# A change to a kernel

A Trainium2 kernel in raw Bass. Each change is traced through the code before it is run; then its result is given, and at the end why.

## The inputs

From the reference program:

~~~python
D_MODEL = 1024
BATCH = 1
SEQ = 256
DEPTH = 4
N_MIXERS = 3
EPS = 1e-6
D_FF = 2816
CONV_WIDTH = 3
MLA_HEADS = 16
Q_LORA = 256
KV_LORA = 128
QK_NOPE = 64
QK_ROPE = 32
QK_HEAD = QK_NOPE + QK_ROPE
V_HEAD = 64
ROPE_THETA = 10000.0
Q_BLOCK = 128
SG_WIDTH = D_MODEL
SG_GROUPS = 8
SG_CHUNK = 128
N_A = (DEPTH + 2) // 3
N_B = (DEPTH + 1) // 3
N_C = DEPTH // 3
DEPTH_2 = 2
PLE_DIM = 256
NORM_EPS = 1e-6
NEG_INF = -1e30
NUM_BUCKETS = 32
MAX_DISTANCE = 128
A_HEADS = 4
A_HEAD_DIM = 64
A_QBLOCK = 128
B_HEADS = 8
B_GROUPS = 2
B_REP = B_HEADS // B_GROUPS
B_HEAD_DIM = 64
B_CMP_LEN = 32
B_CMP_STRIDE = 16
B_CMP_HIDDEN = 256
B_SEL_BLOCK = 64
B_SEL_TOPK = 16
B_WINDOW = 512
B_QBLOCK = 64
B_SEL_FORCE = 1e6
C_HEADS = 8
C_GROUPS = 2
C_REP = C_HEADS // C_GROUPS
C_HEAD_DIM = 64
C_WINDOW = 128
C_QBLOCK = 128
A_WIDTH = A_HEADS * 2 * A_HEAD_DIM
B_WIDTH = B_HEADS * B_HEAD_DIM
B_KV = B_GROUPS * B_HEAD_DIM
C_WIDTH = C_HEADS * C_HEAD_DIM
C_KV = C_GROUPS * C_HEAD_DIM
def setup_inputs(seed=0):
    out = dict(first_inputs(seed))
    for name, value in second_inputs(seed + 1).items():
        if name != "x":
            out[name + "_2"] = value
    return out
def setup_inputs(seed=0):
    import zlib
    import numpy as np
    out = dict(_drawn_inputs(seed))
    spreads = {}
    factors = {'mla_q_norm': 6.178,
     'mla_kv_norm': 4.372,
     'mla_q_gain': 6.528,
     'mla_k_gain': 6.615,
     'sg_v_norm': 11.225,
     'diff_subln_2': 15.92,
     'nsa_cmp_pos_2': 17.116,
     'swa_sinks_2': 70.241,
     'sg_b': 3.834}
    for name, (base, spread) in spreads.items():
        noise = np.random.default_rng([zlib.crc32(name.encode()), seed]).standard_normal(out[name].shape)
        drawn = base * np.exp(spread * noise) if base else spread * noise
        out[name] = jnp.asarray(drawn.astype(out[name].dtype))
    for name, factor in factors.items():
        out[name] = (out[name] * factor).astype(out[name].dtype)
    return out
~~~

## The kernel

This version passes the check below. Parts that the changes do not touch are left out, as marked.

~~~python
from contextlib import ExitStack
import numpy as np
import concourse.bass as bass
from concourse import mybir
ALU = mybir.AluOpType
ACT = mybir.ActivationFunctionType
AX = mybir.AxisListType
F32 = mybir.dt.float32
F32R = mybir.dt.float32r
I32 = mybir.dt.int32
P = 128
TOK = 256
NT = TOK // P
# ... lines 14 to 16 left out
EPS = 1e-6
TILE = 2048
RING = 3
# ... lines 20 to 29 left out
QL, KVL, ROPE, NOPE, VH, QKH, MH = 256, 128, 32, 64, 64, 96, 16
# ... lines 31 to 54 left out
        self.n, self.turn, self.rate, self.before = {}, None, {}, {}
    def next(self, sem, k=1):
        self.n[sem.name] = self.n.get(sem.name, 0) + k
        v = self.n[sem.name]
        if self.turn is not None:
            v = self.turn * self.rate[sem.name] + v
        return v
    def enter(self, turn, rate):
        self.turn, self.rate, self.before = turn, {s.name: r for s, r in rate}, dict(self.n)
# ... lines 64 to 81 left out
def build(nc, A, out, plan=None):
    plan = plan or full_plan()
    with ExitStack() as ctx:
# ... lines 85 to 88 left out
        raw = [sb(f"raw{i}", [P, TILE]) for i in range(RING)]
        w_hi = [sb(f"w_hi{i}", [P, TILE], F32R) for i in range(RING)]
        w_lo = [sb(f"w_lo{i}", [P, TILE], F32R) for i in range(RING)]
# ... lines 92 to 105 left out
        ss = sb("ss", [P, 8])
        nwt = sb("nwt", [P, 64])
        nwv = sb("nwv", [P, 64])
        rstd = sb("rstd", [P, 8])
        half_rstd = rstd[:, NT:2 * NT]
# ... lines 111 to 127 left out
        Q = carve(0, NT, MH, QKH)
        KV = carve(3072, NT, MH, NOPE + VH)
        KF = carve(7168, NT, MH, QKH)
        k_squares = xn[:].rearrange("p t n -> p (t n)").rearrange("p (t h d) -> p t h d", t=NT, h=MH)
        kpe_tmp = carve(15500, 4, NT, 16)
        latent = carve(10240, NT, QL + KVL + ROPE)
        cn = carve(11072, NT, QL + KVL)
        kpe = carve(11840, NT, ROPE)
        rtmp = carve(11904, 4, NT * MH, 16)
        headT = [carve(13952 + 512 * i, 512) for i in range(2)]
        units_buf = sb("units", [P, DEEP, 384])
        S = [units_buf[:, i, :] for i in range(DEEP)]
        q_squares = [v.rearrange("p (h d) -> p h d", h=MH)
                     for v in (units_buf[:].rearrange("p a b -> p (a b)"), carve(13952, MH * QKH))]
# ... lines 142 to 145 left out
        ssh = sb("ssh", [P, 64])
        qscale = sb("qscale", [P, NT * MH])
        rsh = sb("rsh", [P, 64])
# ... lines 149 to 191 left out
        acc = [ctx.enter_context(nc.psum_tensor(f"acc{i}", [P, 512], F32)) for i in range(4)]
        up = [ctx.enter_context(nc.psum_tensor(f"up{i}", [P, 512], F32)) for i in range(4)]
        kv_banks = [up[2], up[3], acc[2], acc[3]]
        q_banks = [acc[0], acc[1], up[2], up[3], acc[2], acc[3], up[0], up[1]]
        landed = [sem(f"landed{i}") for i in range(RING)]
# ... lines 197 to 202 left out
        tile_used = sem("tile_used")
# ... lines 204 to 212 left out
        rs_ready = sem("rs_ready")
# ... lines 214 to 230 left out
        group_done = sem("group_done")
        kv_copied = sem("kv_copied")
        wa_done, ssq_ready = sem("wa_done"), sem("ssq_ready")
        q_squared, kpe_ready, krs_ready, kf_ready = sem("q_squared"), sem("kpe_ready"), sem("krs_ready"), sem("kf_ready")
# ... lines 235 to 311 left out
        def tiles_of(s):
# ... lines 313 to 332 left out
            if s[0] == "mla":
                wa, wq, wkv, wo = A["mla_w_a"][0], A["mla_w_uq"][0], A["mla_w_ukv"][0], A["mla_w_o"][0]
                t = [cols_tile(wa[512 * h:512 * h + 512, :], 4, 0, QL + KVL + ROPE) for h in range(2)]
# ... lines 336 to 345 left out
            if s[0] == "mix":
# ... lines 347 to 358 left out
                for name in ("g0", "g1", "g2", "ck", "b0", "b1", "g3", "g4", "g5", "b2", "b3", "b4", "b5"):
                    if name == "ck":
                        t += [cols_tile(w, KD, W_CKV, P)]
                        continue
# ... lines 363 to 438 left out
        def _(sp):
# ... lines 440 to 446 left out
            sp.dma_start(g_rows[G_MISC:G_MISC + 1, 0:QL], A["mla_q_norm"]).then_inc(gain_in, 16)
            sp.dma_start(g_rows[G_MISC:G_MISC + 1, QL:QL + KVL], A["mla_kv_norm"]).then_inc(gain_in, 16)
            sp.dma_start(g_rows[G_MISC:G_MISC + 1, QL + KVL:QL + KVL + 256],
                          A["diff_subln_2"].rearrange("(o i) d -> o (i d)", o=1)).then_inc(gain_in, 16)
            def slot_free(n):
                if n >= RING:
                    sp.wait_ge(lo_ready, seen.next(lo_ready))
            def load(n, t):
                slot_free(n)
                nk, ncol, parts = t
                dst = tview(raw[n % RING], nk, ncol)
                for cols, src in parts:
                    rows, cols = cols if isinstance(cols, tuple) else (slice(None), cols)
                    sp.dma_start(dst[rows, :, cols], src).then_inc(landed[n % RING], 16)
# ... lines 461 to 472 left out
        def _(act):
# ... lines 474 to 479 left out
            def split_hi(n):
                if n >= n_tiles:
                    return
                act.wait_ge(landed[n % RING], seen.next(landed[n % RING], 16 * parts_of.get(n, 1)))
                c = used_cols[n]
                nc.scalar.activation(w_hi[n % RING][:, 0:c], raw[n % RING][:, 0:c], ACT.Copy).then_inc(hi_ready, 1)
            def consumed(n):
                act.wait_ge(tile_used, seen.next(tile_used))
                split_hi(n + RING)
# ... lines 489 to 498 left out
            def settle():
                if owed:
                    act.wait_ge(acc_done, seen.next(acc_done, QUARTERS))
                    split_hi(owed.pop() + RING)
# ... lines 503 to 506 left out
            def mean_squares():
                for t in range(NT):
                    for h in range(2):
                        cols = slice(512 * h, 512 * h + 512)
                        act.wait_ge(x_ready, seen.next(x_ready))
                        nc.scalar.activation(xn[:, t, cols], x[:, t, cols], ACT.Square, scale=float(D) ** -0.5,
                                             accum_out=ss[:, 2 * t + h:2 * t + h + 1]).then_inc(ss_ready, 1)
# ... lines 514 to 520 left out
            def norm_xs(row):
                for t in range(NT):
                    act.wait_ge(x_ready, seen.next(x_ready, 2))
                    nc.scalar.activation(xn[:, t, :], x[:, t, :], ACT.Square, scale=float(D) ** -0.5,
                                         accum_out=ss[:, t:t + 1]).then_inc(ss_ready, 1)
                    if t == 0:
                        arrive()
                        if starting[0]:
                            split_hi(0)
# ... lines 530 to 537 left out
                    if t == 0:
                        arrive()
                        if starting[0]:
                            split_hi(1)
                if starting[0]:
                    split_hi(2)
# ... lines 544 to 549 left out
            def ffn(s, n0):
                n = n0
                def gated(c, width):
                    if c == 0:
                        act.wait_ge(rs_ready, seen.next(rs_ready))
                    else:
                        act.wait_ge(ff_prodded, seen.next(ff_prodded))
                    for t in range(NT):
                        last = nc.scalar.activation(ff_gate[:, t, 0:width], up[t][:, 0:width], ACT.Silu,
                                                    scale=rstd[:, t:t + 1])
# ... lines 560 to 584 left out
            def conv(s, n0):
                def gate_copied():
                    for t in range(NT):
                        last = nc.scalar.activation(ff_gate[:, t, :], up[t][:], ACT.Copy, scale=rstd[:, t:t + 1])
# ... lines 589 to 593 left out
                act.wait_ge(rs_ready, seen.next(rs_ready))
# ... lines 595 to 600 left out
                act.wait_ge(tile_used, seen.next(tile_used))
                act.wait_ge(z_ready, seen.next(z_ready))
                gate_copied()
                split_hi(n0 + 6 + RING)
# ... lines 605 to 610 left out
                act.wait_ge(tile_used, seen.next(tile_used))
                quarter_hi(3)
                act.wait_ge(z_ready, seen.next(z_ready))
                split_hi(n0 + 13 + RING)
                late.append(n0 + 14)
                owed.append(n0 + 15)
            def exp_unit(u, widths=((1, 0, 256), (0, 256, 384)), sink=None):
                b = u % DEEP
                act.wait_ge(nmax_ready, seen.next(nmax_ready))
                for i, lo, hi in widths:
                    last = nc.scalar.activation(S[b][:, lo:hi], S[b][:, lo:hi], ACT.Exp, bias=nmax[b][:, i:i + 1],
                                                scale=-1.0, accum_out=esum[b][:, i:i + 1])
# ... lines 623 to 629 left out
            def mla(s, n0):
                def latent_squares(t):
                    junk = latent[:, t, 0:QL + KVL]
                    nc.scalar.activation(junk[:, 0:QL], up[t][:, 0:QL], ACT.Square, accum_out=ssh[:, 2 * t:2 * t + 1])
                    nc.scalar.activation(junk[:, QL:], up[t][:, QL:QL + KVL], ACT.Square, scale=float(QL / KVL) ** 0.5,
                                         accum_out=ssh[:, 2 * t + 1:2 * t + 2]).then_inc(ssq_ready, 1)
                def latent_hi(t):
                    act.wait_ge(xT_ready, seen.next(xT_ready))
                    for k in range(3):
                        last = nc.scalar.activation(xT_hi[:, k, t * P:(t + 1) * P], acc[t][:, k * P:(k + 1) * P], ACT.Copy,
                                                    scale=gains[:, k, G_MISC:G_MISC + 1])
                    last.then_inc(xhi_ready, 1)
                def keys_values(t):
                    for g in range(4):
                        if (t, g) != (1, 3):
                            act.wait_ge(group_done, seen.next(group_done))
                        else:
                            act.wait_ge(tile_used, seen.next(tile_used))
                        ps = kv_banks[g][:].rearrange("p (h d) -> p h d", h=4)
                        nc.scalar.activation(KV[:, t, 4 * g:4 * g + 4, :], ps, ACT.Copy)
                        nc.scalar.activation(k_squares[:, t, 4 * g:4 * g + 4, :], ps[:, :, 0:NOPE],
                                             ACT.Square).then_inc(kv_copied, 1)
                act.wait_ge(wa_done, seen.next(wa_done))
                latent_squares(0)
                consumed(n0)
                act.wait_ge(tile_used, seen.next(tile_used))
# ... lines 656 to 663 stand in the diff
                for t in range(NT):
                    nc.scalar.activation(latent[:, t, QL + KVL:], up[t][:, QL + KVL:QL + KVL + ROPE], ACT.Copy,
                                         scale=rstd[:, t:t + 1])
# ... lines 667 to 684 stand in the diff
                                         ACT.Copy).then_inc(ohi_ready, 1)
                for i in range(1, MH + 7):
                    if i - 1 < MH:
                        exp_unit(i - 1)
                    if 0 <= i - 4 < MH:
                        copy_turned(i - 4)
                    if 0 <= i - 6 < MH and (i - 6) % 2:
                        o_hi((i - 6) // 2)
                for j in range(2):
                    consumed(n0 + 5 + j)
                late.append(n0 + 7)
                owed.append(n0 + 8)
            def sg(s, n0, bank0):
                for g in range(2):
                    consumed(n0 + 2 * g)
                    consumed(n0 + 2 * g + 1)
                    for t in range(NT):
                        last = nc.scalar.activation(xn[:, t, 512 * g:512 * g + 512],
                                                    up[(bank0 + 2 * g + t) % 4][:], ACT.Gelu_apprx_tanh)
                    last.then_inc(v_ready, 1)
# ... lines 705 to 713 left out
            def tables(part):
# ... lines 715 to 721 left out
                nc.scalar.activation(ssh[:, 4:8], ssh[:, 0:4], ACT.Exp).then_inc(tab_act, 1)
            def mix(s, n0):
                act.wait_ge(rs_ready, seen.next(rs_ready))
# ... lines 725 to 727 left out
                def dense(name, part):
                    done = tile_end(name, part)
                    if done is not None:
                        act.wait_ge(tile_used, seen.next(tile_used))
# ... lines 732 to 735 left out
                def refill():
                    while used:
                        split_hi(used.pop(0) + RING)
# ... lines 739 to 758 left out
                for j in range(STEPS):
# ... lines 760 to 779 left out
                    if 4 <= j <= 7:
                        h = j - 4
                        act.wait_ge(ya_copied, seen.next(ya_copied))
                        for t in range(NT):
                            last = nc.scalar.activation(ya_junk[:, 2 * h + t, :], YA[:, t, P * h:P * h + P],
                                                        ACT.Square, accum_out=ssh[:, 4 * t + h:4 * t + h + 1])
# ... lines 786 to 806 left out
            def ple(s, n0, bank0):
# ... lines 808 to 810 left out
                act.wait_ge(rs_ready, seen.next(rs_ready))
                for c in range(2):
# ... lines 813 to 816 left out
                    for t, dst in enumerate((gate, prod)):
                        last = nc.scalar.activation(dst[:], up[(bank0 + 4 * c + t) % 4][:], ACT.Sigmoid,
                                                    scale=rstd[:, t:t + 1])
# ... lines 820 to 846 left out
        def _(dve):
            seen = Seen()
            def step(ins):
                ins.then_inc(dve_step, 1)
                dve.wait_ge(dve_step, seen.next(dve_step))
            def split_lo(n):
                if n >= n_tiles:
                    return
                dve.wait_ge(hi_ready, seen.next(hi_ready))
                c = used_cols[n]
                nc.vector.tensor_tensor(w_lo[n % RING][:, 0:c], raw[n % RING][:, 0:c], w_hi[n % RING][:, 0:c].bitcast(F32),
                                        ALU.subtract).then_inc(lo_ready, 1)
            def consumed(n):
                dve.wait_ge(tile_used, seen.next(tile_used))
                split_lo(n + RING)
            def rsqrt(y, v):
                t = nwt[:, 0:y.shape[1]]
                step(nc.vector.tensor_single_scalar(t.bitcast(I32), v.bitcast(I32), 1, ALU.logical_shift_right))
                step(nc.vector.tensor_scalar(y.bitcast(I32), t.bitcast(I32), -1.0, RSQRT_MAGIC, ALU.mult, ALU.add))
                step(nc.vector.tensor_tensor(t, y, y, ALU.mult))
                step(nc.vector.tensor_tensor(t, t, v, ALU.mult))
                step(nc.vector.scalar_tensor_tensor(t, t, -10.0 / 3.0, t, ALU.add, ALU.mult))
                step(nc.vector.scalar_tensor_tensor(y, t, 5.0, y, ALU.add, ALU.mult))
                step(nc.vector.tensor_tensor(t, y, y, ALU.mult))
                step(nc.vector.scalar_tensor_tensor(t, t, -0.5 * 0.375 ** 3, v, ALU.mult, ALU.mult))
                step(nc.vector.scalar_tensor_tensor(y, t, 1.5 * 0.375, y, ALU.add, ALU.mult))
            def rsqrt_mean(y, sums, scale):
                v = nwv[:, 0:y.shape[1]]
                step(nc.vector.tensor_scalar(v, sums, scale, EPS, ALU.mult, ALU.add))
                rsqrt(y, v)
# ... lines 877 to 887 left out
            def settle():
                if owed:
                    split_lo(owed.pop() + RING)
            def row_scales():
                dve.wait_ge(ss_ready, seen.next(ss_ready, QUARTERS))
                halves = ss[:, 0:QUARTERS].rearrange("p (t h) -> p t h", h=2)
                v = nwv[:, 0:NT]
                step(nc.vector.scalar_tensor_tensor(v.rearrange("p (t o) -> p t o", o=1), halves[:, :, 0:1], EPS,
                                                    halves[:, :, 1:2], ALU.add, ALU.add))
                rsqrt(rstd[:, 0:NT], v)
# ... lines 898 to 901 left out
            def add_half(t):
                if pending:
                    for h in range(2):
                        cols = slice(512 * h, 512 * h + 512)
                        dve.wait_ge(acc_done, seen.next(acc_done))
                        nc.vector.scalar_tensor_tensor(x[:, t, cols], acc[2 * t + h][:], pending[0], x[:, t, cols],
                                                       ALU.mult, ALU.add).then_inc(x_ready, 1)
# ... lines 909 to 918 left out
            def norm(row):
                residual()
                row_scales()
                for t in range(NT):
                    last = nc.vector.tensor_scalar(diag[:, t, :], ident, rstd[:, t:t + 1], None, ALU.mult)
# ... lines 924 to 927 left out
            def norm_xs(row, then):
                for t in range(NT):
# ... lines 930 to 933 left out
                    if starting[0] and t == 0:
# ... lines 935 to 939 left out
                        split_lo(0)
# ... lines 941 to 948 left out
                    if starting[0] and t == 0:
                        split_lo(1)
                if starting[0]:
                    split_lo(2)
# ... lines 953 to 957 left out
                row_scale(then == "mix")
            def row_scale(halved=False):
                v = nwv[:, 0:NT]
                step(nc.vector.tensor_scalar(v, ss[:, 0:NT], EPS, None, ALU.add))
                rsqrt(rstd[:, 0:NT], v)
                if halved:
                    step(nc.vector.tensor_scalar(half_rstd, rstd[:, 0:NT], 0.5, None, ALU.mult))
                dve.sem_inc(rs_ready, 1)
# ... lines 966 to 970 left out
            def ffn(s, n0):
                n = n0
                def product(c):
                    dve.wait_ge(ff_gated, seen.next(ff_gated))
                    width, at = (FW, 2) if c < NFC else (CW, 0)
                    for t in range(NT):
                        last = nc.vector.scalar_tensor_tensor(
                            ff_prod[:, t, 0:width], up[at + t][:, FW - width:FW], rstd[:, t:t + 1],
# ... lines 979 to 1007 left out
            def conv(s, n0):
                def gated_input():
                    dve.wait_ge(gate_ready, seen.next(gate_ready))
                    for t in range(NT):
                        last = nc.vector.scalar_tensor_tensor(ff_prod[:, t, :], up[2 + t][:], rstd[:, t:t + 1],
                                                              ff_gate[:, t, :], ALU.mult, ALU.mult)
                    last.then_inc(z_ready, 1)
                def convolved(c, banks):
                    dve.wait_ge(z_turned, seen.next(z_turned, 2))
                    for j in (2, 1, 0):
                        for m in range(4):
# ... lines 1019 to 1023 left out
                            else:
                                y = yconv[:, m, 2 - j:]
                                last = nc.vector.scalar_tensor_tensor(y, z, tap, y, ALU.mult, ALU.add)
# ... lines 1027 to 1045 left out
                dve.wait_ge(tile_used, seen.next(tile_used))
                gated_input()
                split_lo(n0 + 3 + RING)
# ... lines 1049 to 1054 left out
                dve.wait_ge(tile_used, seen.next(tile_used))
                quarter(1, acc[3])
                split_lo(n0 + 7 + RING)
                quarter_lo(1)
                consumed(n0 + 8)
                dve.wait_ge(tile_used, seen.next(tile_used))
                gated_input()
                split_lo(n0 + 9 + RING)
# ... lines 1063 to 1068 left out
                dve.wait_ge(tile_used, seen.next(tile_used))
                quarter(3, up[1])
                quarter_lo(3)
                split_lo(n0 + 13 + RING)
# ... lines 1073 to 1075 left out
            def trig_arguments():
                posf, k = rsh[:, 0:NT], nwt[:, 0:32]
# ... lines 1078 to 1086 left out
                step(nc.vector.tensor_scalar(k, ang, 1.0 / (2 * np.pi), big, ALU.mult, ALU.add))
                step(nc.vector.tensor_scalar(k, k, big, None, ALU.subtract))
                for part in TWO_PI:
                    step(nc.vector.scalar_tensor_tensor(ang, k, -part, ang, ALU.mult, ALU.add))
                step(nc.vector.tensor_scalar(shifted, ang, np.pi / 2, None, ALU.add))
                step(nc.vector.tensor_scalar(k, shifted, np.pi, -2 * np.pi, ALU.is_gt, ALU.mult))
                step(nc.vector.tensor_tensor(shifted, shifted, k, ALU.add))
                step(nc.vector.tensor_scalar(shifted, shifted, PI_IN, -PI_IN, ALU.min, ALU.max))
                nc.vector.tensor_scalar(ang, ang, PI_IN, -PI_IN, ALU.min, ALU.max).then_inc(trig_arg, 1)
            def score_unit(u, scale, near, far, negsink=BIG):
# ... lines 1097 to 1100 left out
                nc.vector.tensor_tensor_reduce(S[b][:, 0:256], acc[u % 2][:, 0:256], far, scale[1], negsink, ALU.add, ALU.min,
                                               nmax[b][:, 1:2])
                nc.vector.tensor_tensor_reduce(S[b][:, 256:384], acc[u % 2][:, 256:384], near, scale[0], negsink, ALU.add,
                                               ALU.min, nmax[b][:, 0:1]).then_inc(nmax_ready, 1)
            def row_sums(u, sink=False):
                b = u % DEEP
                dve.wait_ge(exp_ready, seen.next(exp_ready))
                if sink:
                    step(nc.vector.tensor_tensor(esum[b][:], esum[b][:], esink[b][:], ALU.add))
                nc.vector.reciprocal(rsum[b][:], esum[b][:]).then_inc(rsum_ready, 1)
            def rope(dst, src, w):
                def table(v):
                    if w is None:
                        return v
                    return v.rearrange("p t (o f) -> p t o f", o=1).broadcast_to([P, NT, w, 16])
                c, sn = table(cos[:]), table(sin[:])
                n = NT * (w or 1)
                tmp = [rtmp[:, i, 0:n, :] for i in range(4)]
                if w is not None:
                    tmp = [v.rearrange("p (t h) f -> p t h f", t=NT) for v in tmp]
                a1, a2 = src[..., 0:16], src[..., 16:32]
                nc.vector.tensor_tensor(tmp[0], a1, c, ALU.mult)
                nc.vector.tensor_tensor(tmp[1], a2, sn, ALU.mult)
                nc.vector.tensor_tensor(tmp[2], a2, c, ALU.mult)
                step(nc.vector.tensor_tensor(tmp[3], a1, sn, ALU.mult))
                nc.vector.tensor_tensor(dst[..., 0:16], tmp[0], tmp[1], ALU.subtract)
                step(nc.vector.tensor_tensor(dst[..., 16:32], tmp[2], tmp[3], ALU.add))
            def mla(s, n0):
                def flat(v):
# ... lines 1130 to 1138 stand in the diff
                def latent_lo(t):
                    dve.wait_ge(xhi_ready, seen.next(xhi_ready))
                    for k in range(3):
                        tok = slice(t * P, (t + 1) * P)
                        last = nc.vector.scalar_tensor_tensor(xT_lo[:, k, tok], acc[t][:, k * P:(k + 1) * P],
                                                              gains[:, k, G_MISC:G_MISC + 1], xT_hi[:, k, tok].bitcast(F32),
                                                              ALU.mult, ALU.subtract)
                    last.then_inc(xlo_ready, 1)
                dve.wait_ge(ss_ready, seen.next(ss_ready, NT))
                step(nc.vector.tensor_scalar(ss[:, 6:8], ss[:, 0:NT], EPS, EPS, ALU.add, ALU.mult))
                latent_scaled(0)
# ... lines 1150 to 1161 stand in the diff
                                                   ss[:, 4 + t:5 + t], None, ALU.add)
                step(last)
# ... lines 1164 to 1172 stand in the diff
                step(last)
# ... lines 1174 to 1182 stand in the diff
                def o_lo(j):
                    dve.wait_ge(ohi_ready, seen.next(ohi_ready))
                    nc.vector.tensor_tensor(xT_lo[:, j, :], up[2 + j % 2][:, 0:TOK],
                                            xT_hi[:, j, :].bitcast(F32), ALU.subtract).then_inc(olo_ready, 1)
                    dve.wait_ge(olo_ready, seen.next(olo_ready))
                for i in range(MH + 7):
                    if i < MH:
                        dve.wait_ge(headT_done, seen.next(headT_done))
                        nc.vector.tensor_copy(headT[i % 2][0:QKH, :], up[i % 2][0:QKH, :]).then_inc(headT_ready, 1)
                    if 0 <= i - 1 < MH:
                        score_unit(i - 1, [qscale[:, MH * t + i - 1:MH * t + i] for t in range(NT)], near, far)
# ... lines 1194 to 1200 stand in the diff
                for j in range(2):
                    consumed(n0 + 5 + j)
                late.append(n0 + 7)
                owed.append(n0 + 8)
                pending.append(1.0)
            def sg(s, n0, bank0):
                for h in range(2):
                    dve.wait_ge(ws_turned, seen.next(ws_turned))
                    last = nc.vector.tensor_tensor(
                        wsT[:, 4 * h:4 * h + 4, :], acc[h][:].rearrange("p (g t) -> p g t", g=4),
                        consts[:, C_LOWT:C_LOWT + P].rearrange("p (o t) -> p o t", o=1).broadcast_to([P, 4, P]),
                        ALU.mult)
                last.then_inc(ws_ready, 1)
                for g in range(2):
                    consumed(n0 + 2 * g)
                    consumed(n0 + 2 * g + 1)
                    dve.wait_ge(v_ready, seen.next(v_ready))
                    dve.sem_inc(bank_free, NT)
                    for t in range(NT):
                        last = nc.vector.tensor_tensor_reduce(prod[:], xn[:, t, 512 * g:512 * g + 512],
                                                              xn[:, t, 512 * g:512 * g + 512], 1.0, 0.0, ALU.mult,
                                                              ALU.add, ssh[:, 2 * g + t:2 * g + t + 1])
                        step(last)
                step(nc.vector.tensor_tensor(ssh[:, 0:2], ssh[:, 0:2], ssh[:, 2:4], ALU.add))
                rsqrt_mean(rsh[:, 0:2], ssh[:, 0:2], 1.0 / D)
                for t in range(NT):
                    last = nc.vector.tensor_scalar(xn[:, t, :], xn[:, t, :], rsh[:, t:t + 1], None, ALU.mult)
                last.then_inc(vn_ready, 1)
                for c in range(4):
# ... lines 1230 to 1234 left out
                    for m in range(2):
                        g = 2 * c + m
                        for t in range(NT):
                            last = nc.vector.scalar_tensor_tensor(
                                mixed[:, m, t * P:(t + 1) * P], ps[:, m * TOK + t * P:m * TOK + (t + 1) * P],
                                gains[:, g, G_SGV:G_SGV + 1], sgb[:, g * P:(g + 1) * P], ALU.mult, ALU.add)
# ... lines 1241 to 1250 left out
            def tables(part):
# ... lines 1252 to 1260 left out
                if part == 2:
                    dve.wait_ge(tables_ready, seen.next(tables_ready, 2))
                    dve.wait_ge(tab_act, seen.next(tab_act))
                    for i in range(2):
                        step(nc.vector.tensor_tensor(neglam[:, i:i + 1], ssh[:, 5 + 2 * i:6 + 2 * i],
                                                     ssh[:, 4 + 2 * i:5 + 2 * i], ALU.subtract))
                        step(nc.vector.tensor_scalar(neglam[:, i:i + 1], neglam[:, i:i + 1], -LAM_INIT[i], None, ALU.add))
# ... lines 1268 to 1273 left out
                for i in range(2):
                    for j in range(2):
                        last = nc.vector.tensor_tensor_reduce(nwt[:], lp[:, i, 2 * j, :], lp[:, i, 2 * j + 1, :], 1.0, 0.0,
                                                              ALU.mult, ALU.add, ssh[:, 2 * i + j:2 * i + j + 1])
# ... lines 1278 to 1281 left out
            def broadcast_rstd():
                for t in range(NT):
                    last = nc.vector.tensor_scalar(diag[:, t, :], ident, rstd[:, t:t + 1], None, ALU.mult)
                last.then_inc(diag_ready, 1)
            def mix(s, n0):
# ... lines 1287 to 1295 left out
                dve.wait_ge(tile_used, seen.next(tile_used))
                dve.wait_ge(rb_done, seen.next(rb_done))
                step(nc.vector.tensor_copy(rb[:], acc[0][:, 0:TOK]))
                for t in range(NT):
                    last = nc.vector.tensor_scalar(AV[:, t, :], up[2 + t][:], rstd[:, t:t + 1], None, ALU.mult)
                last.then_inc(dense_dve, 1)
                split_lo(n0 + 1 + RING)
                dve.wait_ge(tile_used, seen.next(tile_used))
                scaled(KC, "bc")
                split_lo(n0 + TILE_AT["bc"] + RING)
                for name, dst in (("aq0", AQ[:, 0:2, :]), ("aq1", AQ[:, 2:4, :]), ("ak0", AK[:, 0:2, :]),
                                  ("ak1", AK[:, 2:4, :])):
                    dve.wait_ge(tile_used, seen.next(tile_used))
                    scaled(dst, name)
                    split_lo(n0 + TILE_AT[name] + RING)
                def blocks(v):
                    if v == 0:
                        dve.wait_ge(kc2_in, seen.next(kc2_in, 16 * 8))
                    for j in range(16):
                        last = nc.vector.tensor_scalar(
                            blk[:, v, j, :].rearrange("p (g b) -> p g b", g=2),
                            KC2[:, v, :, 2 * j:2 * j + 16 * (NCMP - 1) + 1:16], pos2[:, s[1], v, j:j + 1], None, ALU.add)
# ... lines 1318 to 1323 left out
                def dense(name, part):
                    done = tile_end(name, part)
                    if done is not None:
                        dve.wait_ge(tile_used, seen.next(tile_used))
# ... lines 1328 to 1331 left out
                def refill():
                    while used:
                        split_lo(used.pop(0) + RING)
                def evict(name):
# ... lines 1336 to 1339 left out
                    elif name == "v":
                        dve.wait_ge(dense_act, ACT_IN * s[1] + EVICTED["v"][0])
                        nc.vector.tensor_scalar(gB, gB, 0.5, 0.5, ALU.mult, ALU.add)
                        for t in range(NT):
                            last = nc.vector.tensor_scalar(BCV[:, t, 0:384], up[t][:, 0:384], rstd[:, t:t + 1], None, ALU.mult)
# ... lines 1345 to 1362 left out
                def merge(j):
# ... lines 1364 to 1366 left out
                    for t in range(NT):
                        dst = merged[:, t, cols] if br == 0 else gates_of[j][:, t, :]
                        last = nc.vector.scalar_tensor_tensor(dst, gates_of[j][:, t, :], 1.0, up[BANKS[f"b{j}"][t]][:],
                                                              ALU.add, ALU.mult)
# ... lines 1371 to 1374 left out
                    for t in range(NT):
                        last = nc.vector.tensor_tensor(merged[:, t, cols], merged[:, t, cols], gates_of[j][:, t, :], ALU.add)
# ... lines 1377 to 1380 left out
                for j in range(STEPS):
# ... lines 1382 to 1407 left out
                    if j == 8:
                        dve.wait_ge(ya_squares, seen.next(ya_squares, 4))
                        rsqrt_mean(rsh[:, 0:8], ssh[:, 0:8], 1.0 / P)
# ... lines 1411 to 1433 left out
            def score_cmp(u, scale, tab):
# ... lines 1435 to 1438 left out
                for t in range(NT):
                    cols = slice(NCMP * t, NCMP * t + NCMP)
                    last = nc.vector.tensor_tensor_reduce(S[b][:, cols], acc[u % 2][:, cols], tab[:, cols], -scale, BIG,
                                                          ALU.add, ALU.min, nmax[b][:, t:t + 1])
                last.then_inc(nmax_ready, 1)
            def ple(s, n0, bank0):
# ... lines 1445 to 1447 left out
                for c in range(2):
# ... lines 1449 to 1454 left out
                    for t, g in enumerate((gate, prod)):
# ... lines 1456 to 1460 left out
                        nc.vector.tensor_tensor(x[:, t, cols], x[:, t, cols], g[:], ALU.add).then_inc(ple_added, 1)
# ... lines 1462 to 1468 left out
            def final():
                row_scales()
                dve.wait_ge(fin_in, seen.next(fin_in, 16))
                for t in range(NT):
                    last = nc.vector.scalar_tensor_tensor(xn[:, t, :], x[:, t, :], rstd[:, t:t + 1], gfin, ALU.mult,
# ... lines 1474 to 1506 left out
        def _(pe):
# ... lines 1508 to 1524 left out
            def up_matmuls(n, b):
                wh, wl = tview(w_hi[n % RING], KD, CW), tview(w_lo[n % RING], KD, CW)
# ... lines 1527 to 1533 left out
                last.then_inc(tile_used, 1)
            def down_matmuls(n, lh, ll, start, stop):
                wh, wl = tview(w_hi[n % RING], 2, D), tview(w_lo[n % RING], 2, D)
# ... lines 1537 to 1544 left out
                if not stop:
                    last.then_inc(tile_used, 1)
            def down_half(n, lh, ll, t, stop):
                wh, wl = tview(w_hi[n % RING], 2, D), tview(w_lo[n % RING], 2, D)
# ... lines 1549 to 1589 left out
            def token_half(n, nk, width, k0, t, ps, start, stop):
                wh, wl = tview(w_hi[n % RING], nk, width), tview(w_lo[n % RING], nk, width)
# ... lines 1592 to 1596 left out
            def first_pair(n, width, ps):
# ... lines 1598 to 1604 left out
                for h in range(2):
                    pe.wait_ge(xlo_ready, seen.next(xlo_ready))
                    token_half(n + h, 4, width, 4 * h, 1, ps, h == 0, h == 1).then_inc(tile_used, 1)
            def pair(n, ps):
                for h in range(2):
# ... lines 1610 to 1612 left out
                    last.then_inc(tile_used, 1)
            def token_matmuls(n, nk, ncol, col, width, k0, ps, start, stop):
                wh, wl = tview(w_hi[n % RING], nk, ncol), tview(w_lo[n % RING], nk, ncol)
# ... lines 1616 to 1630 left out
            def conv(s, n0):
                def gate_tile(n, ps):
                    pe.wait_ge(lo_ready, seen.next(lo_ready))
                    wh, wl = tview(w_hi[n % RING], KD, CW), tview(w_lo[n % RING], KD, CW)
# ... lines 1635 to 1639 left out
                    last.then_inc(tile_used, 1)
# ... lines 1641 to 1676 left out
                down_half(n0 + 14, conv_hi[2], conv_lo[2], 1, False).then_inc(tile_used, 1)
# ... lines 1678 to 1693 left out
            def mla(s, n0):
                drain_banks()
                width = QL + KVL + ROPE
# ... lines 1697 to 1704 left out
                for h in range(2):
                    pe.wait_ge(xlo_ready, seen.next(xlo_ready))
                    token_half(n0 + h, 4, width, 4 * h, 1, ps, h == 0, h == 1).then_inc(tile_used, 1)
# ... lines 1708 to 1712 left out
                def latent_matmuls(n, nk, ncol, col, width, k0, t, dst):
                    wh, wl = tview(w_hi[n % RING], nk, ncol), tview(w_lo[n % RING], nk, ncol)
# ... lines 1715 to 1717 left out
                                       wh[:, k, col:col + width], wl[:, k, col:col + width], k == 0, k == nk - 1)
                    return last
                for t in range(NT):
                    turn_latent(t)
                    if t == 0:
                        pe.wait_ge(lo_ready, seen.next(lo_ready))
                    pe.wait_ge(xlo_ready, seen.next(xlo_ready))
                    for g in range(4):
                        if t:
                            pe.wait_ge(kv_copied, seen.next(kv_copied))
                        last = latent_matmuls(n0 + 2, 1, 2048, 512 * g, 512, 2, t, kv_banks[g])
                        last.then_inc(group_done if (t, g) != (1, 3) else tile_used, 1)
                for g in range(4):
                    if g % 2 == 0:
                        pe.wait_ge(lo_ready, seen.next(lo_ready))
                    for t in range(NT):
                        if g in (1, 2):
                            pe.wait_ge(kv_copied, seen.next(kv_copied))
                        elif g == 3 and t == 0:
# ... lines 1737 to 1742 stand in the diff
                    b = h % 2
                    for i, v in enumerate((Q, KF)):
                        for t in range(NT):
                            last = pe.transpose(up[b][0:QKH, i * TOK + t * P:i * TOK + (t + 1) * P], v[:, t, h, :], ident)
                    last.then_inc(headT_done, 1)
                def values(h):
                    if h % 2 == 0 and h >= 4:
                        pe.wait_ge(olo_ready, seen.next(olo_ready))
                    ps = up[2 + h // 2 % 2][64 * (h % 2):64 * (h % 2) + VH, 0:TOK]
                    pe.wait_ge(pt_ready, seen.next(pt_ready))
                    pe.matmul(ps, KV[:, 0, h, NOPE:], PT[h % 2][:, 0:256], start=True, stop=False)
                    last = pe.matmul(ps[:, P:TOK], KV[:, 1, h, NOPE:], PT[h % 2][:, 256:384], start=False, stop=True)
                    if h % 2:
                        last.then_inc(o_done, 1)
                for i in range(MH + 5):
                    if i < MH:
                        turn_head(i)
                    if 0 <= i - 1 < MH:
                        pe.wait_ge(headT_ready, seen.next(headT_ready))
                        scores(i - 1, headT[(i - 1) % 2][0:QKH, 0:TOK], headT[(i - 1) % 2][0:QKH, TOK:2 * TOK])
                    if 0 <= i - 4 < MH:
                        turn_unit(i - 4)
                    if 0 <= i - 5 < MH:
# ... lines 1766 to 1775 left out
                down_half(*downs[2], 1, False).then_inc(tile_used, 1)
# ... lines 1777 to 1780 left out
            def sg(s, n0):
# ... lines 1782 to 1788 left out
                for g in range(2):
                    ps = [up[take_bank()][:] for _ in range(NT)]
                    for h in range(2):
                        pe.wait_ge(lo_ready, seen.next(lo_ready))
                        token_matmuls(n0 + 2 * g + h, 4, 512, 0, 512, 4 * h, ps, h == 0, h == 1).then_inc(tile_used, 1)
# ... lines 1794 to 1811 left out
            def ffn(s, n0, then, held):
# ... lines 1813 to 1856 left out
                for j, (c, i) in enumerate(last_tiles):
# ... lines 1858 to 1861 left out
                    else:
                        down_half(n + j, *hidden_of(c, i), 1, False).then_inc(tile_used, 1)
# ... lines 1864 to 1873 left out
            def mix(s, n0):
# ... lines 1875 to 1880 left out
                def dense(name, part):
# ... lines 1882 to 1887 left out
                    if kind in ("ws", "k"):
                        cols = CW if kind == "ws" else P
                        wh, wl = tview(w_hi[n % RING], KD, cols), tview(w_lo[n % RING], KD, cols)
# ... lines 1891 to 1898 left out
                    elif kind == "hid":
# ... lines 1900 to 1902 left out
                        wh, wl = tview(w_hi[(n + part) % RING], KD, CW), tview(w_lo[(n + part) % RING], KD, CW)
# ... lines 1904 to 1907 left out
                    elif kind == "b":
# ... lines 1909 to 1915 left out
                        wh, wl = tview(w_hi[n % RING], 4, FW), tview(w_lo[n % RING], 4, FW)
# ... lines 1917 to 1951 left out
                    if tile_end(name, part) is not None:
                        last.then_inc(tile_used, 1)
# ... lines 1954 to 2078 left out
                down_half(*downs[2], 1, False).then_inc(tile_used, 1)
# ... lines 2080 to 2089 left out
            def ple(s, n0):
# ... lines 2091 to 2098 left out
                for c in range(2):
# ... lines 2100 to 2106 left out
                    wh, wl = tview(w_hi[n % RING], 2, 512), tview(w_lo[n % RING], 2, 512)
# ... lines 2108 to 2114 left out
                    if c == 0:
                        last.then_inc(tile_used, 1)
# ... lines 2117 to 2124 left out
            for i, (s, n0) in enumerate(zip(plan, first)):
# ... lines 2126 to 2130 left out
                elif s[0] == "ffn":
# ... lines 2132 to 2134 left out
                    continue
# ... lines 2136 to 2151 left out
        def _(pool):
# ... lines 2153 to 2214 left out
            def mix(s):
# ... lines 2216 to 2221 left out
                for i, (br, kind, h, _) in enumerate(UNITS):
# ... lines 2223 to 2235 left out
                    if i == 15:
                        pool.wait_ge(ya_scale, seen.next(ya_scale))
                        ya = YA.rearrange("p t (h e) -> p (t h) e", h=4)
                        pool.tensor_tensor(ya, ya, rsh[:, 0:8].rearrange("p (a o) -> p a o", o=1)
                                           .broadcast_to([P, 8, P]), ALU.mult).then_inc(ya_ready, 1)
            def keys():
# ... lines 2242 to 2247 left out
                for t in range(NT):
                    last = pool.tensor_tensor(kpe[:, t, :], latent[:, t, QL + KVL:], g96[:, 1, NOPE:], ALU.mult)
# ... lines 2250 to 2256 left out
                done(pool.tensor_tensor(kpe[:, :, 16:32], tmp[2], tmp[3], ALU.add))
                pool.wait_ge(krs_ready, seen.next(krs_ready))
                def over(t, n):
                    r = rsh[:, 32 + MH * t:48 + MH * t]
                    return r.rearrange("p (h o) -> p h o", o=1).broadcast_to([P, MH, n])
                for t in range(NT):
                    pool.tensor_tensor(KF[:, t, :, 0:NOPE], KV[:, t, :, 0:NOPE], over(t, NOPE), ALU.mult)
                    last = pool.tensor_tensor(KF[:, t, :, NOPE:],
                                              kpe[:, t, :].rearrange("p (o d) -> p o d", o=1).broadcast_to([P, MH, ROPE]),
# ... lines 2266 to 2268 left out
            for s in plan:
                if s[0] == "mla":
                    keys()
                    for h in range(MH):
# ... lines 2273 to 2331 left out
~~~

## The check

Each version is built for the chip and then run in the instruction-level simulator with its race detector on. The run must end, and the outputs must be finite and agree with the reference within bounds. A version can fail by a data race, a semaphore race, a deadlock, NaN or inf, wrong values, a read of memory that it has not written, or a refusal by the build. The simulator fills memory that was never written with NaN and refuses most reads of bytes that still belong to an earlier tile.

## Change 1, to the kernel above

~~~diff
--- before.py
+++ after.py
@@ -656,8 +656,8 @@
                 latent_squares(1)
                 latent_hi(0)
                 split_hi(n0 + 1 + RING)
+                latent_hi(1)
                 keys_values(0)
-                latent_hi(1)
                 keys_values(1)
                 act.wait_ge(rs_ready, seen.next(rs_ready))
                 act.wait_ge(cn_ready, seen.next(cn_ready, 2))
@@ -667,18 +667,22 @@
                     last = nc.scalar.activation(latent[:, t, 0:ROPE], up[t][:, QL + KVL:QL + KVL + ROPE], ACT.Square,
                                                 scale=rstd[:, t:t + 1], accum_out=ss[:, 4 + t:5 + t])
                 last.then_inc(kpe_ready, 1)
-                split_hi(n0 + 2 + RING)
                 for g in range(4):
                     for t in range(NT):
                         if (g % 2, t) != (1, 1):
                             act.wait_ge(group_done, seen.next(group_done))
                         else:
                             act.wait_ge(tile_used, seen.next(tile_used))
-                        nc.scalar.activation(q_squares[t][:, 4 * g:4 * g + 4, :],
-                                             q_banks[2 * g + t][:, 0:384].rearrange("p (h d) -> p h d", h=4),
-                                             ACT.Square).then_inc(q_squared, 1)
-                    if g % 2:
-                        split_hi(n0 + 3 + g // 2 + RING)
+                        heads = q_banks[2 * g + t][:, 0:384].rearrange("p (h d) -> p h d", h=4)
+                        if t == 0:
+                            last = nc.scalar.activation(q_squares[t][:, 4 * g:4 * g + 4, :], heads, ACT.Square)
+                            continue
+                        for h in range(4 * g, 4 * g + 4):
+                            last = nc.scalar.activation(q_squares[t][:, h, :], heads[:, h % 4, :], ACT.Square,
+                                                        accum_out=ssh[:, MH + h:MH + h + 1])
+                last.then_inc(q_squared, 1)
+                for j in range(3):
+                    split_hi(n0 + 2 + j + RING)
                 def o_hi(j):
                     act.wait_ge(o_done, seen.next(o_done))
                     nc.scalar.activation(xT_hi[:, j, :], up[2 + j % 2][:, 0:TOK],
@@ -1130,9 +1134,13 @@
                     return v.rearrange("p t h d -> p (t h) d")
                 def latent_scaled(t):
                     dve.wait_ge(ssq_ready, seen.next(ssq_ready))
-                    v = nwv[:, 0:2]
-                    step(nc.vector.tensor_scalar(v, ssh[:, 2 * t:2 * t + 2], 1.0 / QL, ss[:, 6 + t:7 + t], ALU.mult, ALU.add))
-                    rsqrt(rsh[:, 2 * t:2 * t + 2], v)
+                    n = 2
+                    if t == 1:
+                        nc.vector.tensor_scalar(nwv[:, 2:4], ss[:, 0:NT], EPS, None, ALU.add)
+                        n = 4
+                    step(nc.vector.tensor_scalar(nwv[:, 0:2], ssh[:, 2 * t:2 * t + 2], 1.0 / QL, ss[:, 6 + t:7 + t], ALU.mult,
+                                                 ALU.add))
+                    rsqrt(rsh[:, 2 * t:2 * t + n], nwv[:, 0:n])
                     nc.vector.tensor_scalar(cn[:, t, 0:QL], up[t][:, 0:QL], rsh[:, 2 * t:2 * t + 1], None, ALU.mult)
                     nc.vector.tensor_scalar(cn[:, t, QL:], up[t][:, QL:QL + KVL], rsh[:, 2 * t + 1:2 * t + 2], None,
                                             ALU.mult).then_inc(cn_ready, 1)
@@ -1150,12 +1158,14 @@
                 settle()
                 latent_lo(0)
                 latent_scaled(1)
+                nc.vector.tensor_copy(rstd[:, 0:NT], rsh[:, 4:4 + NT]).then_inc(rs_ready, 1)
                 latent_lo(1)
                 consumed(n0)
-                row_scale()
                 consumed(n0 + 1)
-                dve.wait_ge(kv_copied, seen.next(kv_copied, 8))
-                step(nc.vector.tensor_reduce(ssh[:, 32:64], flat(k_squares), AX.X, ALU.add))
+                for t in range(NT):
+                    dve.wait_ge(kv_copied, seen.next(kv_copied, 4))
+                    last = nc.vector.tensor_reduce(ssh[:, 32 + MH * t:48 + MH * t], k_squares[:, t], AX.X, ALU.add)
+                step(last)
                 dve.wait_ge(kpe_ready, seen.next(kpe_ready))
                 for t in range(NT):
                     last = nc.vector.tensor_scalar(ssh[:, 32 + MH * t:48 + MH * t], ssh[:, 32 + MH * t:48 + MH * t],
@@ -1164,9 +1174,14 @@
                 rsqrt_mean(rsh[:, 32:64], ssh[:, 32:64], 1.0 / QKH)
                 dve.sem_inc(krs_ready, 1)
                 gain_of_q = g96[:, 0, :].rearrange("p (o d) -> p o d", o=1).broadcast_to([P, 4, QKH])
+                dve.wait_ge(tile_used, seen.next(tile_used))
+                seen.next(group_done, 7)
                 for g in range(4):
                     for t in range(NT):
-                        dve.wait_ge(q_squared, seen.next(q_squared))
+                        if (g % 2, t) != (1, 1):
+                            dve.wait_ge(group_done, seen.next(group_done))
+                        else:
+                            dve.wait_ge(tile_used, seen.next(tile_used))
                         last = nc.vector.tensor_tensor(Q[:, t, 4 * g:4 * g + 4, :],
                                                        q_banks[2 * g + t][:, 0:384].rearrange("p (h d) -> p h d", h=4),
                                                        gain_of_q, ALU.mult)
@@ -1174,9 +1189,8 @@
                 dve.wait_ge(trig_done, seen.next(trig_done))
                 rope(Q[:, :, :, NOPE:], Q[:, :, :, NOPE:], MH)
                 dve.sem_inc(qk_ready, 1)
-                for t in range(NT):
-                    last = nc.vector.tensor_reduce(ssh[:, MH * t:MH * t + MH], q_squares[t], AX.X, ALU.add)
-                step(last)
+                dve.wait_ge(q_squared, seen.next(q_squared))
+                step(nc.vector.tensor_reduce(ssh[:, 0:MH], q_squares[0], AX.X, ALU.add))
                 rsqrt_mean(rsh[:, 0:32], ssh[:, 0:32], 1.0 / QKH)
                 step(nc.vector.tensor_scalar(qscale[:], rsh[:, 0:32], -float(QKH) ** -0.5, None, ALU.mult))
                 far, near = consts[:, C_CAUSAL:C_CAUSAL + 256], consts[:, C_CAUSAL + 128:C_CAUSAL + 256]
@@ -1194,7 +1208,7 @@
                     if 0 <= i - 2 < MH:
                         row_sums(i - 2)
                     if i in (3, 5, 7):
-                        consumed(n0 + 2 + (i - 3) // 2)
+                        split_lo(n0 + 2 + (i - 3) // 2 + RING)
                     if 0 <= i - 6 < MH and (i - 6) % 2:
                         o_lo((i - 6) // 2)
                 dve.wait_ge(turned, seen.next(turned, DEEP))
@@ -1737,6 +1751,7 @@
                             pe.wait_ge(kpe_ready, seen.next(kpe_ready))
                         last = latent_matmuls(n0 + 3 + g // 2, 2, 768, 384 * (g % 2), 384, 0, t, q_banks[2 * g + t])
                         last.then_inc(group_done if (g % 2, t) != (1, 1) else tile_used, 1)
+                pe.wait_ge(q_squared, seen.next(q_squared))
                 pe.wait_ge(qk_ready, seen.next(qk_ready))
                 pe.wait_ge(kf_ready, seen.next(kf_ready))
                 def turn_head(h):
~~~

### Trace

1. The hunks in order.
- ACT: `latent_hi(1)` moves before `keys_values(0)`; touches `xT_ready`, `xhi_ready`, `group_done`, `acc[1]`.
- ACT q loop: `split_hi(n0+2..4+RING)` moves after the loop; t=1 squares go per head with `accum_out=ssh[:, 16+h]`; `q_squared` rises once instead of 8 times; reads `q_banks`.
- DVE `latent_scaled(1)`: also writes `nwv[:, 2:4]`; `rsqrt` covers `rsh[:, 2:6]`.
- DVE: `row_scale()` is replaced by a copy `rsh[:, 4:6]` to `rstd`; the k reduce is split per t, waiting `kv_copied` 4 and 4.
- DVE q loop: waits on `tile_used` and `group_done` instead of `q_squared`; reads `q_banks`.
- DVE: `q_squared` wait, one reduce into `ssh[:, 0:16]`.
- DVE: `consumed` becomes a bare `split_lo`.
- PE: new `q_squared` wait before `turn_head`.

2. Does the move of `latent_hi(1)` make a cycle? It waits `xT_ready` from PE's `turn_latent(1)`. PE's t=0 groups wait only on `lo_ready` and `xlo_ready`, which comes from `latent_lo(0)` after `latent_hi(0)`. Then PE runs `turn_latent(1)`, and only after it waits `xlo_ready` and `kv_copied`. DVE runs `latent_scaled(1)` after `latent_lo(0)`; it needs `ssq_ready` from `latent_squares(1)`, already issued. The body of `turn_latent` is left out; its printed callers show no dependence on `keys_values(0)`. `latent_hi(1)` reads `acc[1]`, and `kv_banks` are `up[2], up[3], acc[2], acc[3]`, so the banks are disjoint.

3. The `nwv` and `rsh` writes. For t=1 the unstepped write of `nwv[:, 2:4]` is followed by `step(...)` on `nwv[:, 0:2]` before `rsqrt` reads `nwv[:, 0:4]`. The DVE queue is in order, and the step waits for the later instruction to complete. `rsqrt` ends on a `step`, so `rsh[:, 4:6]` is complete before the copy into `rstd`. The value is `ss + EPS` through the same `rsqrt`, identical to `row_scale`. `rs_ready` rides on the copy, one increment as before, and ACT reads `rstd` only behind `act.wait_ge(rs_ready, ...)`. The t=0 scalars `rsh[:, 0:2]` are untouched by the t=1 write.

4. The k reduce. After `kv_copied` base+4, DVE reads `k_squares[:, 0]` while ACT may write `k_squares[:, 1]`: different bytes of `xn`. Outputs `ssh[:, 32:48]` and `ssh[:, 48:64]` match the old `ssh[:, 32:64]`. Total count stays 8.

5. Counts of `tile_used` on DVE. PE raises it at n0, n0+1 (values b+1, b+2), at kv (1,3) (b+3), at q (g=1,t=1) (b+4) and q (g=3,t=1) (b+5). New DVE code: `consumed(n0)` b+1, `consumed(n0 + 1)` b+2, the new wait b+3, loop b+4 and b+5. The three removed `consumed` waits are replaced one for one, so `consumed(n0 + 5 + j)` still takes b+6, b+7.

6. Counts of `group_done`. PE raises it 7 times for kv (8 groups less (1,3)) and 6 times for q. `seen.next(group_done, 7)` skips to 7; DVE then waits 8 (g0,t0), 9 (g0,t1), 10 (g1,t0), `tile_used` for (g1,t1), 11, 12, 13, `tile_used` for (g3,t1). These are the values ACT waits on. Whether other stages raise `group_done` before `mla` is not printed; no such use appears in the printed lines.

7. The ring refill. PE's q tiles n0+3 and n0+4 take `lo_ready` from refills triggered by `consumed(n0)` and `split_hi(n0 + 1 + RING)`, both unchanged. The moved `split_hi(n0+5..n0+7)` sit after ACT's waits on b+3, b+4, b+5, so `w_hi` slots are free. SP's `slot_free` for tile n0+5 needs `lo_ready` of n0+2, long done. For n0+6 it needs `lo_ready` of n0+3, for n0+7 that of n0+4, both done by DVE's early `consumed` calls. DVE's `split_lo` at i=3,5,7 waits `hi_ready`, which ACT raises before `exp_unit(0)`. No cycle forms here.

8. Who orders the two readers of `q_banks`? Before the change, ACT squared bank (g,t) with `.then_inc(q_squared, 1)` and DVE waited `dve.wait_ge(q_squared, ...)` before its `tensor_tensor` on the same bank, so the DVE read began after the ACT read completed. That wait is removed. Now ACT waits `group_done >= 8` and reads `acc[0][:, 0:384]`; DVE waits `group_done >= 8` and reads `acc[0][:, 0:384]` too, all 128 partitions.

9. Does another wait order them? The last ACT-raised semaphores DVE waits on before its q loop are `kv_copied` and `kpe_ready`. `kpe_ready` rises on the instruction just before ACT's q loop, so it places DVE after the rope squares, not after any q square. The only `q_squared` wait on DVE now comes after the whole loop and after `rope`. In the other direction, ACT's q loop waits only on PE's `group_done` and `tile_used`. Bank by bank: `acc[0]`, `acc[1]`, `up[2]`, `up[3]`, `acc[2]`, `acc[3]`, `up[0]`, `up[1]` are each read by ACT and DVE with no edge between them. DVE spends about eleven stepped instructions after `kpe_ready`, while ACT may issue four activations per t=1 bank; for g=3 both engines wait on PE, which itself waits `kpe_ready`, so the overlap is also real in time. The Trainium skill, page "PSUM — Partial Sum Buffer", states that two engines on the same bank and quadrant at once raise `PSUM_COLLISION`, a ScalarE read against a VectorE read included, and that colliding readers mostly get wrong data. This is an unordered same-bank pair, present on every schedule as a missing order.

10. PE's later overwrite. `turn_head` writes `up[0]`, `up[1]` and `scores` writes `acc`. The new `pe.wait_ge(q_squared, ...)` covers ACT's reads, and `qk_ready` after `rope`'s final step covers DVE's. That edge is closed.

11. `accum_out` into `ssh[:, 16:32]`. ACT writes these during the q loop; DVE at that time touches `ssh[:, 32:64]`, and earlier `ssh[:, 0:4]`. DVE reads `ssh[:, 0:32]` after `q_squared`, raised on ACT's last activation in a FIFO queue. The DVE write of `ssh[:, 0:16]` follows the same wait. `accum_out` of width one with a `[P, 96]` PSUM input is the form `latent_squares` uses, and each column gets one instruction summing 96 values, matching the old reduce.

12. Weighing. Counts balance, no cycle shows, values are preserved and operands are legal. The one fault is steps 8 and 9: ACT and DVE read the same PSUM banks with the ordering wait removed, first at `acc[0]` for g=0, t=0. The forecast is a PSUM bank conflict flagged as a data race; the remaining chance of a pass rests on the detector not counting read against read.

Verdict before the run: it fails with a data race (chance of passing: 22 in 100).

### Result

The version failed with a data race.

~~~text
PsumBankConflict: PSUM bank conflict (core 0): DVE READ(acc0) and the earlier Activation READ(acc0) both use PSUM bank 0, partitions 0-31, and nothing orders them: the earlier instruction is Activation instruction #321 and engine DVE is only synchronized with Activation instructions through #320.
Prior Instruction I-1883 : ACT Activation wait:S[group_done]>=8 out=[dt.float32@units_set:[[1536, 128], [1, 384]]] in=[dt.float32@acc0_set:[[512, 128], [1, 384]], 0, 1, 0] func=ActivationFunctionType.Square 
Current Instruction I-5486 : DVE TensorTensor wait:S[group_done]>=8 out=[dt.float32@arena_set:[[15880, 128], [1, 384]]] in=[dt.float32@acc0_set:[[512, 128], [1, 384]], dt.float32@g96_set:[[192, 128], [0, 4], [1, 96]]] op=AluOpType.mult 
~~~

## Trying a fix

Steps 8 and 9: Activation I-1883 and DVE I-5486 read acc0 after the same group_done>=8, DVE synchronized only through Activation #320, not #321. Every q bank needs an ACT-to-DVE edge; raising q_squared per bank again supplies all eight and keeps the per-head sums.

~~~diff
--- before.py
+++ after.py
@@ -676,10 +676,11 @@
                         heads = q_banks[2 * g + t][:, 0:384].rearrange("p (h d) -> p h d", h=4)
                         if t == 0:
-                            last = nc.scalar.activation(q_squares[t][:, 4 * g:4 * g + 4, :], heads, ACT.Square)
+                            nc.scalar.activation(q_squares[t][:, 4 * g:4 * g + 4, :], heads,
+                                                 ACT.Square).then_inc(q_squared, 1)
                             continue
                         for h in range(4 * g, 4 * g + 4):
                             last = nc.scalar.activation(q_squares[t][:, h, :], heads[:, h % 4, :], ACT.Square,
                                                         accum_out=ssh[:, MH + h:MH + h + 1])
-                last.then_inc(q_squared, 1)
+                        last.then_inc(q_squared, 1)
                 for j in range(3):
                     split_hi(n0 + 2 + j + RING)
@@ -1183,4 +1184,5 @@
                         else:
                             dve.wait_ge(tile_used, seen.next(tile_used))
+                        dve.wait_ge(q_squared, seen.next(q_squared))
                         last = nc.vector.tensor_tensor(Q[:, t, 4 * g:4 * g + 4, :],
                                                        q_banks[2 * g + t][:, 0:384].rearrange("p (h d) -> p h d", h=4),
@@ -1190,5 +1192,4 @@
                 rope(Q[:, :, :, NOPE:], Q[:, :, :, NOPE:], MH)
                 dve.sem_inc(qk_ready, 1)
-                dve.wait_ge(q_squared, seen.next(q_squared))
                 step(nc.vector.tensor_reduce(ssh[:, 0:MH], q_squares[0], AX.X, ALU.add))
                 rsqrt_mean(rsh[:, 0:32], ssh[:, 0:32], 1.0 / QKH)
@@ -1752,5 +1753,5 @@
                         last = latent_matmuls(n0 + 3 + g // 2, 2, 768, 384 * (g % 2), 384, 0, t, q_banks[2 * g + t])
                         last.then_inc(group_done if (g % 2, t) != (1, 1) else tile_used, 1)
-                pe.wait_ge(q_squared, seen.next(q_squared))
+                pe.wait_ge(q_squared, seen.next(q_squared, 8))
                 pe.wait_ge(qk_ready, seen.next(qk_ready))
                 pe.wait_ge(kf_ready, seen.next(kf_ready))
~~~

Each DVE product now waits for the ACT square of its own bank; on t=1 the last of four heads raises the count. ACT raises q_squared eight times, DVE takes eight single waits, and PE waits for eight, so the count balances; the later DVE wait, which would ask for a ninth, is gone. ACT's loop waits only on PE, so no cycle appears. The remaining risk is a second fault that the bank conflict hid, likely in left-out lines. Chance of passing: 85 in 100.

The patched version passed the check.

The run confirms that the patched version has no conflict left that the check finds; it was not run on a chip. The patch cures the fault. It gives up the single `q_squared` rise and DVE's freedom to read a bank before ACT has squared it. DVE's `group_done` waits and PE's wait for 8 are now implied by other waits, while DVE's `tile_used` waits still advance its count for `consumed(n0 + 5 + j)`. The try says that every q bank needs an ACT-to-DVE edge; an edge from DVE's product to ACT's square would order the pair as well. By the printed lines, the single rise could also stay if DVE took its one `q_squared` wait before its q loop instead of after it; neither form was run.

## Why change 1 failed

The deciding rule is in the Trainium skill, page "PSUM — Partial Sum Buffer": two engines may not use one bank and quadrant at once, read against read included. By that page a chip is harmed when the reads overlap: it raises `PSUM_COLLISION` and the readers mostly get wrong data (not run for this kernel). Before the change, DVE's wait inside the q loop protected these reads.

The trace in hindsight. The forecast of failure was right, and steps 8 and 9 decided it. Step 9's claim that the overlap is real in time is not shown: the message reports a missing order, and nothing printed times the two engines. Step 11 is inexact about the width: `latent_squares` sums inputs of 256 and 128 columns, not 96, though the form is the same. Step 2 rested on the left-out `turn_latent`, step 6 on unprinted `group_done` uses; the value in the message agrees with step 6's first wait. The first result settles step 12's doubt: the detector counts read against read. The patched version's pass showed no second fault.

To carry over. When a change removes a wait between two engines that use one PSUM bank and quadrant, check that some other chain of waits, in either direction, still orders their accesses, since even two reads collide when they overlap.
